# A change to a kernel

A Trainium2 kernel in Tile. Each change is traced through the code before it is run; then its result is given, and at the end why.

## The inputs

From the reference program:

~~~python
D_MODEL = 1024
BATCH = 1
SEQ = 512
DEPTH = 1
SB_HEADS = 8
SB_HEAD_DIM = 64
SB_WIDTH = SB_HEADS * SB_HEAD_DIM
MLA_HEADS = 8
MLA_NOPE_DIM = 64
MLA_ROPE_DIM = 32
MLA_V_DIM = 64
MLA_Q_RANK = 384
MLA_KV_RANK = 256
MLA_QK_DIM = MLA_NOPE_DIM + MLA_ROPE_DIM
MLA_WIDTH = MLA_HEADS * MLA_V_DIM
ROPE_THETA = 10000.0
Q_BLOCK = 128
N_GROUPS = 4
EXPERTS_PER_GROUP = 8
N_EXPERTS = N_GROUPS * EXPERTS_PER_GROUP
TOP_K_IN_GROUP = 2
D_EXPERT = 256
DEEPNORM_ALPHA = (2.0 * DEPTH) ** 0.25
DEEPNORM_BETA = (8.0 * DEPTH) ** -0.25
LN_EPS = 1e-5
RMS_EPS = 1e-6
IN_SPLITS = (SB_WIDTH, SB_WIDTH, SB_WIDTH, MLA_Q_RANK, MLA_KV_RANK, MLA_ROPE_DIM, D_MODEL, D_MODEL)
IN_COLS = sum(IN_SPLITS)
N_MOD = 6
kernel_name = "hybrid_sb_mla_hmoe_deepnorm_adaln"
~~~

## The kernel

This version passes the check below. Parts that the changes do not touch are left out, as marked.

~~~python
import math
from collections import deque
from contextlib import ExitStack
import concourse.bass as bass
import concourse.tile as tile
from concourse import mybir
from concourse.bass import ds
from concourse.bass_types import dram_disjoint_views
from concourse.masks import make_identity
from concourse._compat import with_exitstack
F32 = mybir.dt.float32
F32R = mybir.dt.float32r
BF16 = mybir.dt.bfloat16
I32 = mybir.dt.int32
# ... lines 15 to 17 left out
AX = mybir.AxisListType
PSUM = bass.MemoryType.PSUM
DRAM = bass.MemoryType.DRAM
P = 128
D = 1024
S = 512
NT = S // P
KD = D // P
H = 8
HP = H // 2
NE = 32
DE = 256
CAP = 64
NSLOT = 2 * S
NPAD = NSLOT + 64
NF, NTL = 6, 3
YO = 14 * 192 + 2 * 128 + 8 * 96 + 8 * 64
NOVR = 640
NY = YO + NOVR
# ... lines 37 to 40 left out
ALPHA = 2.0 ** 0.25
# ... lines 42 to 50 left out
def tile_layer(ctx: ExitStack, tc: tile.TileContext, x, c, positions, w_ada, b_ada, w_in, mla_q_norm_g, w_q_up,
# ... lines 52 to 55 left out
    PE, ACT, DVE, POOL, SP = nc.tensor, nc.scalar, nc.vector, nc.gpsimd, nc.sync
    def gran(tag, shape, dtype=F32, name=None):
        return mp.tile([P] + shape, dtype, name=name or tag, tag=tag, bufs=1)
# ... lines 59 to 65 left out
    def tmp(tag, shape, dtype=F32, name=None):
        return mp.tile([P] + shape, dtype, name=name or tag, tag=tag, bufs=2)
# ... lines 68 to 70 left out
    cp = ctx.enter_context(tc.tile_pool(name="cp", bufs=1))
    mp = ctx.enter_context(tc.tile_pool(name="mp", bufs=1))
    dr = ctx.enter_context(tc.tile_pool(name="dr", bufs=1, space=DRAM))
# ... lines 74 to 76 left out
    ident = cp.tile([P, P], F32, name="ident")
# ... lines 78 to 92 left out
    POOL.affine_select(triu, triu, [[1, P]], ALU.is_gt, 0.0, base=0, channel_multiplier=-1)
    onesb = cp.tile([P, P], BF16, name="onesb")
    POOL.memset(onesb, 1.0)
    onesf = cp.tile([P, P], F32, name="onesf")
# ... lines 97 to 106 left out
        u.row = row_
        row_ += P * u.ntl
    units = [pairs[0], pairs[1], pairs[2], quads[0], pairs[3], quads[1], pairs[4], pairs[5], pairs[6], pairs[7], quads[2], quads[3]]
    Ys = dr.tile([2 * S, D], F32, name="Ys")
    Yv = dr.tile([NOVR, D], F32, name="Yv")
    zero = [(y, lo) for y, n in ((Ys, 2 * S), (Yv, NOVR)) for lo in range(0, n, P)]
    def zero_fill(n):
        for y, lo in zero[:n]:
# ... lines 115 to 129 left out
    ps = tc.tile_pool(name="ps", bufs=1, space=PSUM)
    ps_ = ps.__enter__()
    def pt(tag, bufs, name):
        return ps_.tile([P, 512], F32, tag=tag, bufs=bufs, name=name)
# ... lines 134 to 164 left out
    rtx = cp.tile([P, 1280], F32, name="rtx")
# ... lines 166 to 198 left out
        ACT.activation(part(uh, j), px, AF.Identity, bias=sh1c[:, j:j + 1], scale=s1c[:, j:j + 1])
# ... lines 200 to 204 left out
        lo = tmp("wlo", [768], F32R, "w1l")
# ... lines 206 to 215 left out
    class Queue:
# ... lines 217 to 220 left out
        def ahead(self, i, ns=2):
            for n in range(i, min(i + 1 + ns, len(self.items))):
                it = self.items[n]
# ... lines 224 to 226 left out
            for n in range(i, min(i + ns, len(self.items))):
                it = self.items[n]
# ... lines 229 to 427 left out
    def split_kr():
        raw = raws["kr"]
        ext = raw[:, :, P:256]
        for lo, a, n in ((0, 0, 32), (32, 0, 32), (64, 0, 32), (96, 16, 16), (112, 0, 16)):
# ... lines 432 to 443 left out
    for i, key, off, lo, n in ((3, "d3", 0, C_KVD, 256), (4, "d3", P, C_KVD, 256), (0, "d0", 0, C_QD, 256), (1, "d0", P, C_QD, 256), (2, "d2", 0, C_QD + 256, P)):
# ... lines 445 to 453 left out
    with tc.manual_schedule(engines={mybir.EngineType.Activation}):
        fq.until("k3")
        ACT.activation(rtab, ang, AF.Sin, scale=rc[:, 2:3])
# ... lines 457 to 502 left out
    def attention(score, v, oh, ol, npull, lag, before=None):
# ... lines 504 to 523 left out
    def weights_sb(z, W):
        be = tmp("be", [512], F32, "be")
        al = tmp("al", [512], F32, "al")
# ... lines 527 to 649 left out
    def score_mla(h, i):
# ... lines 651 to 654 left out
        st = mp.tile([P, 4], F32, name="st", tag="st", bufs=4)
# ... lines 656 to 677 left out
    gate1, gate2 = gate[:, 0, :], gate[:, 1, :]
# ... lines 679 to 691 left out
    wg = rt2[:, 320:640].rearrange("p (k n) -> p k n", n=40)
# ... lines 693 to 722 left out
    xhd = dr.tile([S, D], F32, name="xhd")
    xnd = dr.tile([S // 2, D], F32, name="xnd")
# ... lines 725 to 746 left out
    stats = {}
    for t in range(NT):
        stats[t] = cp.tile([P, 2, 6], F32, name=f"stats{t}")
# ... lines 750 to 756 left out
        hi, lo = wo[nh, k // 4]
        mh, ml = mixh[:, k, t * P:(t + 1) * P], mixl[t // 2][:, k, (t % 2) * P:(t % 2 + 1) * P]
        for n, (u_, w_) in enumerate(((mh, hi), (ml, hi), (mh, lo))):
# ... lines 760 to 762 left out
    etags = ["B2", "B3", "G3", "G0", "G1", "W0", "raw", "raw", "R4", "R5", "W1", "B0", "Q1", "G2", "B1"]
    NG = len(etags)
    egran = {}
# ... lines 766 to 772 left out
    def gran_tile(i):
        sl = i % NG
        if sl not in egran:
# ... lines 776 to 778 left out
    def load_gran(i, eng=None):
# ... lines 780 to 782 left out
        sl = i % NG
        gran_tile(i)
        kw = {}
        if eng is not None:
            if ("n", e) not in gval:
                gval["n", e] = SP.value_load(cni[0:1, e:e + 1], min_val=0, max_val=S)
            kw = dict(cond=gval["n", e] > 0)
        if e < NF:
            wsel = lambda w_, k: w_[0, e].rearrange("(p k) f -> p k f", k=k)
        else:
            if ("e", e) not in gval:
                gval["e", e] = SP.value_load(eid[0:1, e:e + 1], min_val=0, max_val=NE - 1)
            er = gval["e", e]
            wsel = lambda w_, k: w_[0][ds(er, 1)].rearrange("a (p k) f -> (a p) k f", k=k)
        if q < 2:
            t = egran[sl].rearrange("p (s k f) -> p s k f", s=2, k=4)
            for s_, w_ in enumerate((w_exp_gate, w_exp_up)):
                SP.dma_start(t[:, s_], wsel(w_, KD)[:, 4 * q:4 * q + 4, :], **kw)
        else:
            t = egran[sl].rearrange("p (k d) -> p k d", k=2)
            SP.dma_start(t, wsel(w_exp_down, 2), **kw)
        ew[e, q] = t
    for nh, kh in ((0, 0), (0, 1), (1, 0), (1, 1)):
        fq.add("wo", load_wo(nh, kh), lambda: 0, lambda w: iter(()))
    fq.until("ymla")
    for nh, kh in ((0, 0), (0, 1)):
        load_wo(nh, kh)() if ("wo", nh, kh) not in raws else None
        split_wo(nh, kh)
    a4 = [pt(t, 2, f"o{n}") for n, t in enumerate(("z", "z", "t", "t"))]
# ... lines 812 to 814 left out
    for k in range(KD):
        if k == 4:
            split_wo(1, 0)
            lng1 = gran("W1", [2, D], F32, "lng1")
# ... lines 819 to 821 left out
            for n, v in enumerate((ln1_g, ln1_b)):
                SP.dma_start(lng1[:, n], v[0].partition_broadcast(P))
            ACT.activation(lng1, lng1, AF.Copy, scale=ALPHA)
# ... lines 825 to 833 left out
    for lo, us in ((0, pairs), (16, quads[0:3]), (28, quads[3:4])):
        POOL.iota(rtab_s[:, lo:lo + len(us) * us[0].nb], [[384, len(us)], [us[0].r, us[0].nb]], base=us[0].row, channel_multiplier=0,
                  allow_small_or_imprecise_dtypes=True)
    iot = cp.tile([P, P], F32, name="iot")
    POOL.iota(iot, [[1, P]], base=0, channel_multiplier=0, allow_small_or_imprecise_dtypes=True)
    pcol = cp.tile([P, 1], F32, name="pcol")
    POOL.iota(pcol, [[0, 1]], base=0, channel_multiplier=1, allow_small_or_imprecise_dtypes=True)
    kc = cp.tile([P, 36], F32, name="kc")
    for o, v in ((kc[:, 0:32], iot[:, 0:32]), (kc[:, 32:33], pcol)):
        POOL.tensor_scalar(o, v, -32768.0, float(NF) * 32768.0, ALU.mult, ALU.add)
        POOL.tensor_scalar(o, o, 0.0, None, ALU.max)
        POOL.tensor_tensor(o, o, v, ALU.subtract)
    POOL.tensor_copy(kc[:, 33:34], pcol)
    pcol1 = kc[:, 32:33]
    tcon = cp.tile([P, 8], F32, name="tcon")
    for t in range(NT):
        POOL.memset(tcon[:, 2 * t:2 * t + 2], float(P * t))
    mv = cp.tile([P, NT, 4], F32, name="mv")
# ... lines 852 to 860 left out
    def norm1(t):
        r = xr[t // 2][:, t % 2, :]
        m = mv[:, t, :]
        DVE.bn_aggr(m[:, 0:2], stats[t])
        ACT.activation(m[:, 2:3], m[:, 1:2], AF.Sqrt, bias=epsr[:, 1:2])
        DVE.reciprocal(m[:, 2:3], m[:, 2:3])
        DVE.scalar_tensor_tensor(m[:, 3:4], m[:, 0:1], -1.0, m[:, 2:3], ALU.mult, ALU.mult)
        DVE.scalar_tensor_tensor(c2, cs0, m[:, 3:4], cs1, ALU.mult, ALU.add)
    def norm1_out(t):
        r = xr[t // 2][:, t % 2, :]
        m = mv[:, t, :]
        v = tmp("wlo", [D], F32, "xh")
        ACT.activation(v.rearrange("p (k q) -> p k q", k=KD), r.rearrange("p (q k) -> p k q", k=KD), AF.Identity,
                       bias=m[:, 3:4], scale=m[:, 2:3])
        POOL.dma_start(xhd[t * P:(t + 1) * P, :], v)
        if t < 2:
            ACT.activation(r, r, AF.Identity, bias=m[:, 3:4], scale=m[:, 2:3])
    def norm1_affine(t):
        r = xr[t // 2][:, t % 2, :]
        for n, op in ((0, ALU.mult), (1, ALU.add)):
            DVE.tensor_tensor(r, r, lng1[:, n], op)
        POOL.dma_start(xnd[t * P:(t + 1) * P, :], r)
    def affine_t(dst, src, tag, name):
        for hh in range(2):
            px = pt(tag, 2, name)
            for k in range(4):
                PE.transpose(px[:, k * P:(k + 1) * P], src[:, (hh * 4 + k) * P:(hh * 4 + k + 1) * P], ident)
            for k in range(4):
                kk = hh * 4 + k
                if hh:
                    ACT.activation(dst(kk), px[:, k * P:(k + 1) * P], AF.Identity, bias=vc[:, 1, kk:kk + 1], scale=vc[:, 0, kk:kk + 1])
                else:
                    DVE.tensor_scalar(dst(kk), px[:, k * P:(k + 1) * P], vc[:, 0, kk:kk + 1], vc[:, 1, kk:kk + 1], ALU.mult, ALU.add)
    vTs, pls = {}, {}
    def route_half(t, hh):
        r = xr[t // 2][:, t % 2, :]
        if hh == 0:
            vTs[t] = tmp("whi", [KD, P], F32, "vT")
            pls[t] = pt("t", 2, "pl")
        px = pt("z", 2, "pu")
        for k in range(4):
            PE.transpose(px[:, k * P:(k + 1) * P], r[:, (hh * 4 + k) * P:(hh * 4 + k + 1) * P], ident)
        pv = px.rearrange("p (k n) -> p k n", k=4)
        DVE.tensor_copy(vTs[t][:, 4 * hh:4 * hh + 2, :], pv[:, 0:2])
        ACT.copy(vTs[t][:, 4 * hh + 2:4 * hh + 4, :], pv[:, 2:4])
        for k in range(4 * hh, 4 * hh + 4):
            PE.matmul(pls[t][:, 0:40], vTs[t][:, k, :], wg[:, k, :], start=(k == 0), stop=(k == KD - 1))
    def route(t):
        L = Lg[:, t, :]
        DVE.scalar_tensor_tensor(L, pls[t][:, 0:40], mv[:, t, 2:3], c2, ALU.mult, ALU.add)
# ... lines 911 to 913 left out
        DVE.tensor_scalar(ixf[:, t, 0:4], iot[:, 0:4], ixf[:, t, 0:1], NEG, ALU.not_equal, ALU.mult)
        el = L[:, 8:40].rearrange("p (g e) -> p g e", g=4)
        DVE.tensor_tensor(el, el, ixf[:, t, 0:4].unsqueeze(2).to_broadcast([P, 4, 8]), ALU.add)
# ... lines 917 to 919 left out
        for j in range(2):
            DVE.tensor_scalar(A[:, t, j, :], iot[:, 0:32], ixf[:, t, j:j + 1], None, ALU.is_equal)
# ... lines 922 to 925 left out
    ah = {t: pt("fil", 2, "oh") for t in range(2)}
# ... lines 927 to 929 left out
    for t in range(NT):
        a = ah[t] if t < 2 else pt("fil", 2, "oh")
# ... lines 932 to 950 left out
    with tc.manual_schedule(engines={mybir.EngineType.Pool}):
        norm1_out(NT - 1)
        POOL.memset(gran_tile(13)[0:1, 0:1], 0.0)
    def count(*ts):
        for t in ts:
# ... lines 956 to 963 left out
    with tc.manual_schedule(engines={mybir.EngineType.DVE}):
# ... lines 965 to 967 left out
        DVE.tensor_tensor(cnt[:, 1, :], cnt[:, 1, :], cnt[:, 0, :], ALU.subtract)
        DVE.tensor_scalar(cnt[:, 1, 2:32], cnt[:, 1, 2:32], cnt[:, 0, 1:2], None, ALU.subtract)
        rk = cp.tile([P, NT, 32], F32, name="rk")
        DVE.tensor_tensor(rk, prk[:, 0:128].rearrange("p (t e) -> p t e", t=NT), cnt[:, 1, :].unsqueeze(1).to_broadcast([P, NT, 32]), ALU.add)
        DVE.tensor_scalar(rk[:, :, 1], prk[:, 0:128].rearrange("p (t e) -> p t e", t=NT)[:, :, 1], -1.0, float(NSLOT - 1), ALU.mult, ALU.add)
        posf = cp.tile([P, NT, 2], F32, name="posf")
        pm_ = ring("w")[:, 0:2 * P].rearrange("p (t j e) -> p t j e", t=NT, j=2)
        DVE.tensor_tensor(pm_, A, rk.unsqueeze(2).to_broadcast([P, NT, 2, 32]), ALU.mult)
        DVE.reduce_sum(posf, pm_, axis=AX.X)
# ... lines 977 to 980 left out
        DVE.tensor_scalar(hlf[:, 0, :], hlf[:, 0, :], MAGIC, None, ALU.subtract)
        DVE.scalar_tensor_tensor(hlf[:, 1, :], hlf[:, 0, :], -float(P), pf8, ALU.mult, ALU.add)
        lo1 = tmp("al", [8, P], BF16, "lo1")
        DVE.tensor_tensor(lo1, iot.unsqueeze(1).to_broadcast([P, 8, P]), hlf[:, 1, :].unsqueeze(2).to_broadcast([P, 8, P]), ALU.is_equal)
        hi1 = cp.tile([P, 8, 3, 8], BF16, name="hi1")
        DVE.tensor_tensor(hi1[:, :, 0, :], iot[:, 0:8].unsqueeze(1).to_broadcast([P, 8, 8]), hlf[:, 0, :].unsqueeze(2).to_broadcast([P, 8, 8]), ALU.is_equal)
        DVE.tensor_scalar(hi1[:, :, 1, :], hi1[:, :, 0, :], pcol, None, ALU.mult)
        DVE.tensor_tensor(hi1[:, :, 2, :], hi1[:, :, 0, :], tcon.unsqueeze(2).to_broadcast([P, 8, 8]), ALU.mult)
# ... lines 989 to 992 left out
        gidx = cp.tile([P, 8], I32, name="gidx")
        gidx_at = DVE.tensor_tensor(gidx, gif[:, 0, :], gif[:, 1, :], ALU.add).ins
    fl = cp.tile([1, 16], I32, name="fl")
    posy = cp.tile([P, NT, 2], F32, name="posy")
    row0 = identb.bitcast(F32)[:, 0:32]
    yo = onesf.rearrange("p (a e) -> p a e", a=4)
    ks = ring("sc")
    k32 = ks[0:32].rearrange("p (a e) -> p a e", e=32)
    row = lambda ap, n: ap.unsqueeze(1).to_broadcast([32, n, 32])
    col = lambda ap, n: ap.unsqueeze(2).to_broadcast([32, n, 32])
    i32 = ident[0:32, 0:32]
    cols = kc[0:32]
    with tc.issue_after(gidx_at), tc.manual_schedule(engines={mybir.EngineType.DVE}):
        DVE.scalar_tensor_tensor(ks[:, 0:32], cnt[:, 0, :], 32.0, kc[:, 0:32], ALU.mult, ALU.add)
        DVE.tensor_tensor(k32[:, 1:3], cnt[0:32], row(i32, 2), ALU.mult)
        DVE.reduce_sum(cols[:, 34:36], k32[:, 1:3], axis=AX.X)
        DVE.tensor_scalar(cols[:, 32:33], cols[:, 34:35], 32.0, cols[:, 32:33], ALU.mult, ALU.add)
        DVE.tensor_scalar(k32[:, 3], k32[:, 0], cols[:, 32:33], None, ALU.is_gt)
        DVE.reduce_sum(cols[:, 0:1], k32[:, 3], axis=AX.X)
        DVE.tensor_scalar(k32[:, 4], iot[0:32, 0:32], cols[:, 0:1], None, ALU.is_equal)
        DVE.tensor_tensor(k32[:, 5:8], row(k32[:, 4], 3), col(cols[:, 33:36], 3), ALU.mult)
        PE.matmul(prk[:, 256:352], onesf[0:32], k32[:, 5:8], start=True, stop=True)
        DVE.tensor_tensor(k32[:, 8], k32[:, 4], rtab_s, ALU.mult)
        DVE.reduce_sum(cols[:, 1:2], k32[:, 8], axis=AX.X)
        DVE.tensor_tensor(k32[:, 8], i32, cols[:, 1:2].to_broadcast([32, 32]), ALU.mult)
        PE.matmul(prk[:, 352:384], onesf[0:32], k32[:, 8], start=True, stop=True)
        by_slot = prk[:, 256:352].rearrange("p (a e) -> p a e", a=3)
        DVE.tensor_copy(cni, by_slot[:, 1])
        DVE.tensor_reduce(fl[:, 0:8], cni[0:1, 0:16].rearrange("p (u b) -> p u b", b=2), AX.X, ALU.max)
        DVE.tensor_reduce(fl[:, 8:12], cni[0:1, 16:32].rearrange("p (u b) -> p u b", b=4), AX.X, ALU.max)
        DVE.tensor_copy(eid, by_slot[:, 0])
        for t in range(NTL):
            for lo, hi, r in ((0, 16, 64), (16, 32, 32)):
                DVE.tensor_scalar(sti[:, t, lo:hi], by_slot[:, 2, lo:hi], float(r * t), float(NSLOT), ALU.add, ALU.min)
        DVE.tensor_copy(row0, prk[:, 352:384])
    def y_rows():
        y2 = gate1[:, 0:512].rearrange("p (a t e) -> p a t e", a=4, t=NT)
        DVE.tensor_scalar(pcol1, pcol, 1.0, None, ALU.add)
        bc = lambda ap: ap.unsqueeze(1).to_broadcast([P, NT, 32])
        rk3, sel_, pm_ = y2[:, 0], y2[:, 1], y2[:, 2:4]
        DVE.tensor_scalar(yo[:, 0, :], cnt[:, 0, :], float(-CAP * NTL), 0.0, ALU.add, ALU.max)
        DVE.tensor_tensor_scan(yo[:, 1, :], yo[:, 0, :], yo[:, 0, :], 0.0, ALU.add, ALU.bypass)
        DVE.tensor_tensor(yo[:, 1, :], yo[:, 1, :], yo[:, 0, :], ALU.subtract)
        DVE.tensor_scalar(yo[:, 1, :], yo[:, 1, :], float(YO - CAP * NTL), None, ALU.add)
        DVE.tensor_scalar(yo[:, 3, :], row0, float(quads[0].row), None, ALU.is_ge)
        DVE.tensor_scalar(yo[:, 2, :], yo[:, 3, :], -32.0, 64.0, ALU.mult, ALU.add)
        DVE.tensor_scalar(yo[:, 3, :], yo[:, 3, :], 32.0, 64.0, ALU.mult, ALU.add)
        DVE.tensor_tensor(rk3, rk, bc(cnt[:, 1, :]), ALU.subtract)
        DVE.tensor_scalar(rk3[:, :, 1], rk[:, :, 1], -1.0, float(NSLOT - 1), ALU.mult, ALU.add)
        DVE.tensor_tensor(sel_, rk3, bc(yo[:, 2, :]), ALU.is_ge)
        DVE.tensor_tensor(pm_[:, 0], rk3, bc(yo[:, 2, :]), ALU.subtract)
        DVE.tensor_tensor(pm_[:, 0], pm_[:, 0], bc(yo[:, 2, :]), ALU.is_ge)
        DVE.tensor_tensor(pm_[:, 0], pm_[:, 0], sel_, ALU.add)
        DVE.tensor_tensor(pm_[:, 0], pm_[:, 0], bc(yo[:, 3, :]), ALU.mult)
        DVE.tensor_tensor(yo[:, 3, :], row0, yo[:, 1, :], ALU.subtract)
        DVE.tensor_tensor(pm_[:, 0], pm_[:, 0], bc(yo[:, 3, :]), ALU.add)
        DVE.tensor_scalar(sel_, rk3, float(CAP * NTL), None, ALU.is_lt)
        DVE.tensor_tensor(sel_, sel_, pm_[:, 0], ALU.mult)
        DVE.tensor_tensor(rk3, rk3, bc(yo[:, 1, :]), ALU.add)
        DVE.tensor_tensor(rk3, rk3, sel_, ALU.add)
        for j in range(2):
            DVE.tensor_tensor(pm_[:, j], A[:, :, j, :], rk3, ALU.mult)
            DVE.reduce_sum(posy[:, :, j], pm_[:, j], axis=AX.X)
    yix = msk_mla.bitcast(I32)[:, 0:NYT]
    yhl = msk_mla.bitcast(F32)[:, 40:56].rearrange("p (a n) -> p a n", a=2)
    trow = msk_mla.bitcast(F32)[:, 56:64]
    def y_index():
        p8 = posy.rearrange("p t j -> p (t j)")
        POOL.iota(trow.rearrange("p (t j) -> p t j", j=2), [[P, NT], [S, 2]], base=0, channel_multiplier=0, allow_small_or_imprecise_dtypes=True)
        DVE.tensor_scalar(yhl[:, 0, :], p8, 1.0 / P, -0.49609375, ALU.mult, ALU.add)
        DVE.tensor_scalar(yhl[:, 0, :], yhl[:, 0, :], MAGIC, None, ALU.add)
        DVE.tensor_scalar(yhl[:, 0, :], yhl[:, 0, :], MAGIC, None, ALU.subtract)
        DVE.scalar_tensor_tensor(yhl[:, 1, :], yhl[:, 0, :], -float(P), p8, ALU.mult, ALU.add)
        lo = gate1[:, 512:1024].bitcast(BF16).rearrange("p (n m) -> p n m", n=8)
        DVE.tensor_tensor(lo, iot.unsqueeze(1).to_broadcast([P, 8, P]), yhl[:, 1, :].unsqueeze(2).to_broadcast([P, 8, P]), ALU.is_equal)
        hi = gate1[:, 0:8 * NYT].bitcast(BF16).rearrange("p (n a c) -> p n a c", n=8, a=2)
        DVE.tensor_tensor(hi[:, :, 1, :], iot[:, 0:NYT].unsqueeze(1).to_broadcast([P, 8, NYT]), yhl[:, 0, :].unsqueeze(2).to_broadcast([P, 8, NYT]), ALU.is_equal)
        DVE.tensor_scalar(hi[:, :, 0, :], hi[:, :, 1, :], pcol1, None, ALU.mult)
        DVE.tensor_tensor(hi[:, :, 1, :], hi[:, :, 1, :], trow.unsqueeze(2).to_broadcast([P, 8, NYT]), ALU.mult)
        return lo, hi
    def y_index_out(lo, hi):
# ... lines 1074 to 1077 left out
        yf = gate1[:, 320:320 + 2 * NYT].rearrange("p (a n) -> p a n", a=2)
        DVE.tensor_scalar(yf[:, 0], px3[:, 0], 0.5, float(4 * NY), ALU.is_lt, ALU.mult)
        DVE.scalar_tensor_tensor(yf[:, 1], px3[:, 0], -1.0, yf[:, 0], ALU.add, ALU.add)
        DVE.tensor_tensor(yix, px3[:, 1], yf[:, 1], ALU.add)
    XAB = [gran(t, [4, NPAD], F32, f"X{t}") for t in ("RA", "RB")]
    for t in XAB:
        POOL.memset(t[:, :, NSLOT:NPAD], 0.0)
    xgs = {}
    def gather(*ns):
        for n in ns:
            xgs[n] = tmp("wlo" if n > 3 else "whi", [D], F32, "xg")
            POOL.indirect_dma_start(out=xgs[n], out_offset=None, in_=xhd[:, :],
                                    in_offset=bass.IndirectOffsetOnAxis(ap=gidx[:, n:n + 1], axis=0),
                                    bounds_check=S - 1, oob_is_err=False)
    def gathered(tags, *ns):
        for n in ns:
            affine_t(lambda k: XAB[k // 4][:, k % 4, n * P:(n + 1) * P], xgs[n], tags[n % len(tags)], "pxg")
    wt = cp.tile([P, NT, 7], F32, name="wt")
    eg = cp.tile([P, NT, 4], F32, name="eg")
    def combine_weights():
        DVE.tensor_tensor(eg, Lg[:, :, 0:4], gm[:, :, 0:1].to_broadcast([P, NT, 4]), ALU.subtract)
        ACT.activation(eg, eg, AF.Exp)
        DVE.reduce_sum(wt[:, :, 0], eg, axis=AX.X)
        DVE.tensor_tensor(wt[:, :, 1], em[:, :, 1], em[:, :, 0], ALU.subtract)
# ... lines 1102 to 1104 left out
        DVE.reciprocal(wt[:, :, 5], wt[:, :, 4])
        DVE.tensor_tensor(wt[:, :, 6], wt[:, :, 5], wt[:, :, 2], ALU.mult)
    w12 = (wt[:, :, 5], wt[:, :, 6])
    NOV, TOV, OV0 = 12, 5, CAP * NTL
    NB = 32 * TOV
    ov = cp.tile([P, NOV, 4], F32, name="ov")
    ovi = cp.tile([1, NOV, 2], I32, name="ovi")
    ovn = cp.tile([1, 1], I32, name="ovn")
    pq = posf[:, 0, :]
    with tc.issue_after(gidx_at):
        DVE.tensor_scalar(pq[:, 0:1], pcol, -2.0, float(CAP - 1), ALU.mult, ALU.add)
        DVE.memset(pq[:, 1:2], 1.0)
    ovt = gate1[:, 0:5 * 32 * TOV].rearrange("p (a e k) -> p a e k", a=5, e=32)
    def overflow_list():
        over = ovt
        for k in range(TOV):
            lim = float(OV0 + CAP * k)
            DVE.tensor_scalar(over[:, 0, :, k], cnt[:, 0, :], lim, None, ALU.is_gt)
            DVE.tensor_scalar(over[:, 2, :, k], cnt[:, 1, :], lim, None, ALU.add)
            DVE.memset(over[:, 2, 1, k:k + 1], float(NSLOT - CAP) - lim)
            DVE.tensor_scalar(over[:, 3, :, k], cnt[:, 0, :], lim, None, ALU.subtract)
            DVE.tensor_scalar(over[:, 4, :, k], yo[:, 1, :], lim - YO, None, ALU.add)
        has = over[:, 0].rearrange("p e k -> p (e k)")
        at = over[:, 1].rearrange("p e k -> p (e k)")
        DVE.tensor_tensor_scan(at, has, has, 0.0, ALU.add, ALU.bypass)
        DVE.tensor_copy(ovn, at[0:1, NB - 1:NB])
        DVE.tensor_tensor(at, at, has, ALU.mult)
    def overflow_item(j):
        over = ovt
        mp_ = tmp("al", [2, 32, TOV], F32, "mp_")
        mm, pr = mp_[:, 0], mp_[:, 1]
        DVE.tensor_scalar(mm, over[:, 1], float(j + 1), None, ALU.is_equal)
        for q, v in enumerate((iot[:, 0:32].unsqueeze(2).to_broadcast([P, 32, TOV]), over[:, 2], over[:, 3], over[:, 4])):
            DVE.tensor_tensor(pr, mm, v, ALU.mult)
            DVE.reduce_sum(ov[:, j, q:q + 1], pr, axis=AX.XY)
    MS = {mybir.EngineType.Pool, mybir.EngineType.SP, mybir.EngineType.PE}
    pgu, phT, py1 = [None] * 3, None, []
    xT, hs, hT, ys = {}, {}, {}, {}
    def xcopy(n, t):
        if n >= len(units) or t >= units[n].ntl:
            return
        u = units[n]
        if n == 0:
            xt = (rings["w"][0], rtx[:, 0:1024], rings["sc"][0])[t]
            xt = (xt.rearrange("p a n -> p (a n)") if t != 1 else xt).rearrange("p (k r) -> p k r", k=KD)
            for b in range(2):
                lo = NSLOT - (t + 1) * u.r if b else t * u.r
                for hh in range(2):
                    o, i = xt[:, 4 * hh:4 * hh + 4, u.r * b:u.r * (b + 1)], XAB[hh][:, :, lo:lo + u.r]
                    (ACT.copy if hh else DVE.tensor_copy)(o, i[:, :, ::-1] if b else i)
            xT[u, t] = xt
            return
        xt = tmp("wlo" if t else "whi", [KD, P], F32, f"xT{t}")
        eng = ACT if t else DVE
        for b, e in enumerate(u.es):
            o = eng.value_load(sti[0:1, t, e:e + 1], min_val=0, max_val=NSLOT)
            for hh in range(2):
                (ACT.copy if eng is ACT else eng.tensor_copy)(xt[:, 4 * hh:4 * hh + 4, u.r * b:u.r * (b + 1)], XAB[hh][:, :, ds(o, u.r)])
        xT[u, t] = xt
    def gate_up(u, t, ps_t, ks=range(KD)):
        for k in ks:
            for b, e in enumerate(u.es):
                rows = slice(u.r * b, u.r * (b + 1))
                PE.matmul(ps_t[rows, :], xT[u, t][:, k, rows], ew[e, k // 4][:, :, k % 4, :], start=(k == 0), stop=(k == KD - 1))
    def act_h(u, t, ps_t):
        if t >= u.ntl:
            return
        if t < 2:
            hs[u, t] = tmp("al", [2, DE], F32, "sl")
        sl = hs[u, min(t, 1)][:, t // 2, :]
        ACT.activation(sl, ps_t[:, 0:DE], AF.Silu)
        DVE.tensor_tensor(sl, ps_t[:, DE:2 * DE], sl, ALU.mult)
    def h_tr(u, t):
        o = 256 if t == 1 else 0
        h = hs[u, min(t, 1)][:, t // 2, :].rearrange("p (q k) -> p k q", k=2)
        for k in range(2):
            PE.transpose(phT[:, o + k * P:o + (k + 1) * P], h[:, k, :], ident)
    def h_copy(u, t):
        if t >= u.ntl:
            return
        o = 256 if t == 1 else 0
        if t < 2:
            hT[u, t] = tmp("be", [2, 2, P], F32, "hT")
        DVE.tensor_copy(hT[u, min(t, 1)][:, t // 2], phT[:, o:o + 256].rearrange("p (k n) -> p k n", k=2))
    def down(u, t, pys, nhs=(0, 1)):
        for nh in nhs:
            for k in range(2):
                for b, e in enumerate(u.es):
                    rows = slice(u.r * b, u.r * (b + 1))
                    PE.matmul(pys[nh][rows, :], hT[u, min(t, 1)][:, t // 2, k, rows],
                              ew[e, 2][:, k, nh * 512:(nh + 1) * 512], start=(k == 0), stop=(k == 1))
    yb = [rings["w"][0].rearrange("p a n -> p (a n)"), rings["sc"][0].rearrange("p a n -> p (a n)"), rtx[:, 0:1024]]
    def y_evac(u, t, pys):
        if t < u.ntl:
            y = yb[t]
            for nh in range(2):
                cols_ = slice(nh * 512, (nh + 1) * 512)
                DVE.tensor_tensor(y[:, cols_], pys[nh], gate2[:, cols_], ALU.mult)
    Yt = dram_disjoint_views(Ys, NYT)
    def scatter(y, c):
        POOL.indirect_dma_start(out=Yt[c][:, :], out_offset=bass.IndirectOffsetOnAxis(ap=yix[:, c:c + 1], axis=0), in_=y, in_offset=None,
                                bounds_check=2 * S - 1, oob_is_err=False)
    def y_store(u, ts):
        for t in ts:
            if t < u.ntl:
                scatter(yb[t], u.row // P + t)
    def tiles(u, f, run, t=1):
        if t < u.ntl:
            with tc.If(f > u.r * t):
                run(t)
# ... lines 1215 to 1259 stand in the diff
            combine_weights()
        ACT.activation(warm, warm, AF.Silu)
        gather(0, 7, 1, 6)
        gathered("tz", 0, 7)
        xcopy(0, 0)
        ps0 = pt("fil", 2, "pgu0")
        gate_up(units[0], 0, ps0, range(2))
        gather(2, 5)
        gathered("tz", 1, 6)
        load_after(14)
        gather(3, 4)
        xcopy(0, 1)
        xcopy(0, 2)
        gate_up(units[0], 0, ps0, range(2, 5))
        pgu[1:3] = pt("av", 1, "pgu1"), pt("fil", 2, "pgu2")
        phT = pt("m", 1, "phT")
        for t in (pgu[1], pgu[2], phT):
            DVE.memset(t, 0.0)
        gathered("tz", 2, 5)
        gate_up(units[0], 0, ps0, range(5, KD))
        act_h(units[0], 0, ps0)
        fs = {}
        def more_tiles(n, q=(0, 1)):
            u = units[n]
            if u.ntl > 1:
                if n not in fs:
                    fs[n] = PE.value_load(fl[0:1, u.fl:u.fl + 1], min_val=0, max_val=S)
                tiles(u, fs[n], lambda t: gate_up(u, t, pgu[t], range(4 * q[0], 4 * q[-1] + 4)))
            for i in range(q[0] * u.nb, (q[-1] + 1) * u.nb):
# ... lines 1289 to 1291 left out
                act_h(u, 2, pgu[2])
        more_tiles(0)
        gathered("tz", 3)
        h_tr(units[0], 0)
        h_copy(units[0], 0)
        gathered("tz", 4)
        py1 = [pt("t", 2, f"py1_{n}") for n in range(2)]
        for t in range(3):
            xcopy(1, t)
        for t in py1:
            DVE.memset(t, 0.0)
        start.__exit__(None, None, None)
        for n, u in enumerate(units):
            more = n + 1 < len(units)
            un = units[n + 1] if more else None
            pipe = n > 0 and more and u.nb == 2 and un.nb == 2
            if pipe:
                ps0 = pt("fil", 2, "pgu0")
                gate_up(un, 0, ps0, range(4))
                h_tr(u, 0)
                h_copy(u, 0)
                gate_up(un, 0, ps0, range(4, KD))
                act_h(un, 0, ps0)
            if n not in fs:
                more_tiles(n)
            f = fs.get(n)
            if not more:
                last = tc.manual_schedule(engines={mybir.EngineType.DVE, mybir.EngineType.Activation})
                last.__enter__()
# ... lines 1321 to 1337 stand in the diff
            h_copy(u, 1)
            h_copy(u, 2)
            down(u, 0, py0, (1,))
            y_evac(u, 0, py0)
            if more and n:
                y_store(u, (0,))
            tiles(u, f, lambda t: down(u, t, py1 if t == 1 else pgu[1:3]))
            y_evac(u, 1, py1)
            y_evac(u, 2, pgu[1:3])
            if n == 0:
                y_rows()
                lohi = y_index()
            if n == 1:
                overflow_list()
            if 2 <= n < 2 + NOV // 2:
                overflow_item(2 * n - 4)
                overflow_item(2 * n - 3)
            for i in range(u.nb):
# ... lines 1356 to 1369 stand in the diff
                    more_tiles(1)
                    y_index_out(*lohi)
# ... lines 1372 to 1383 stand in the diff
            e.tensor_tensor(rs[t].rearrange("p (q k) -> p q k", k=KD), xv[:, t % 2, :].rearrange("p (k q) -> p q k", k=KD),
# ... lines 1385 to 1437 stand in the diff
        for t in range(NT):
            gt = gran(etags[10 + t], [2, D], F32, f"gt{t}")
            for j in range(2):
                SP.dma_start(gt[:, j, :], Ys[j * S + t * P:j * S + (t + 1) * P, :])
            gts.append(gt)
# ... lines 1443 to 1521 stand in the diff
        "w_router_expert", "b_router_expert", "w_exp_gate", "w_exp_up", "w_exp_down", "ln2_g", "ln2_b"]
def rope_constants():
    import numpy as np
    inv = (1.0 / (10000.0 ** (np.arange(0, 32, 2, dtype=np.float32) / np.float32(32.0)))).astype(np.float32)
    r = np.zeros((P, 4), np.float32)
    for p in range(P):
        r[p, 0] = inv[p % 16]
        r[p, 1] = 0.0 if p >= 96 else math.pi / 2
        r[p, 2] = -1.0 if 96 <= p < 112 else 1.0
        r[p, 3] = 0.0 if p >= 96 else 0.25
    return r
_OUTS = [((1, 512, 1024), "float32")]
def kernel(**inputs):
    import numpy as _np
    import concourse.bacc as _bacc
    from concourse.bass_utils import run_bass_kernel_spmd as _run
    nc = _bacc.Bacc("TRN2", target_bir_lowering=False, num_devices=1)
    arrays, args = {}, []
    for name in _INS + ["rope_const"]:
        a = rope_constants() if name == "rope_const" else _np.ascontiguousarray(inputs[name])
        arrays[f"in_{name}_dram"] = a
        args.append(nc.dram_tensor(f"in_{name}_dram", a.shape, mybir.dt.from_np(a.dtype), kind="ExternalInput").ap())
    for i, (shape, dtype) in enumerate(_OUTS):
        dt = mybir.dt.from_np(_np.dtype(dtype))
        args.append(nc.dram_tensor(f"out_{i}_dram", shape, dt, kind="ExternalOutput").ap())
    with tile.TileContext(nc) as tc:
        tile_layer(tc, *args)
    r = _run(nc, [arrays], core_ids=[0])
    got = tuple(r.results[0][f"out_{i}_dram"] for i in range(len(_OUTS)))
    return got[0]
~~~

## The check

Each version is built for the chip and then run in the instruction-level simulator with its race detector on. The run must end, and the outputs must be finite and agree with the reference within bounds. A version can fail by a data race, a semaphore race, a deadlock, NaN or inf, wrong values, a read of memory that it has not written, or a refusal by the build. The simulator fills memory that was never written with NaN and refuses most reads of bytes that still belong to an earlier tile. Tile gives a tile its slot at its first write; tiles of one tag take their slots in the order in which the code first writes them, while other ready work may be reordered; a deadlock over slots is found when the kernel is built.

## Change 1, to the kernel above

~~~diff
--- before.py
+++ after.py
@@ -1215,45 +1215,91 @@
                 tiles(u, f, run, t + 1)
     lng1, xv, *axr = (egran[i].rearrange("p (a d) -> p a d", a=2) for i in (6, 8, 7, 9))
     lng2 = [rtx[:, 0:D], None]
-    lrow, pick = [], cp.tile([36, 4], F32R, name="pick")
+    lr16 = rtx[0:16, 1024:1280]
+    acol = cp.tile([16, 1], F32, name="acol")
     def norm_rows():
-        raw = tmp("wlo", [D], F32, "lraw")
-        DVE.memset(raw[0:36], 0.0)
-        for lo in (0, 32):
-            for i, v in enumerate((ln2_g, ln2_b, ln1_g, ln1_b)):
-                POOL.dma_start(raw[lo + i:lo + i + 1], v)
-        lrow.append(raw)
-    def split_rows():
-        raw = lrow[0]
-        lrow[0] = tmp("wlo", [D], F32R, "lrow")
-        DVE.tensor_copy(lrow[0][0:36], raw[0:36])
-        DVE.tensor_tensor(lrow[0][32:36], raw[32:36], lrow[0][32:36].bitcast(F32), ALU.subtract)
-        DVE.tensor_tensor(pick, ident[0:36, 0:4], ident[0:36, 32:36], ALU.add)
+        for i, v in enumerate((ln2_g, ln2_b, ln1_g, ln1_b)):
+            SP.dma_start(lr16[4 * i:4 * i + 4], v[0].rearrange("(c n) -> c n", c=4))
+    def scale_rows():
+        DVE.reduce_sum(acol, ident[0:16, 8:16], axis=AX.X)
+        DVE.tensor_scalar(acol, acol, ALPHA - 1.0, 1.0, ALU.mult, ALU.add)
+        DVE.tensor_scalar(lr16, lr16, acol, None, ALU.mult)
     selw = gate1.rearrange("p (a t n) -> p a t n", a=2, t=NT)
-    def select_rows():
+    def select_rows(a):
         u, one = units[-1], rk.rearrange("p t e -> p (t e)")
-        POOL.tensor_scalar(onesf, iot, float(u.row), None, ALU.add)
-        for a in range(u.ntl):
-            if a:
-                POOL.tensor_scalar(onesf, onesf, float(P), None, ALU.add)
+        if a < u.ntl:
+            POOL.tensor_scalar(onesf, iot if a == 0 else onesf, float(u.row if a == 0 else P), None, ALU.add)
             for t in range(NT):
                 POOL.tensor_scalar(selw[:, a, t], onesf, posy[:, t, 0:1], w12[0][:, t:t + 1], ALU.is_equal, ALU.mult)
                 POOL.tensor_scalar(one, onesf, posy[:, t, 1:2], w12[1][:, t:t + 1], ALU.is_equal, ALU.mult)
                 POOL.tensor_tensor(selw[:, a, t], selw[:, a, t], one, ALU.add)
+    sel_ = []
+    dg = gate1.rearrange("p (t j n) -> p t j n", t=NT, j=2)
     def select_tr():
+        sel_.append(tmp("wlo", [2, NT, P], F32, "sely"))
         for a in range(units[-1].ntl):
             pse = pt("z", 2, "pse")
             for t in range(NT):
                 PE.transpose(pse[:, t * P:(t + 1) * P], selw[:, a, t], ident)
-            ACT.copy(sel_y[:, a].rearrange("p t n -> p (t n)"), pse)
-    sel_y = egran[1][:, D:2 * D].rearrange("p (a t n) -> p a t n", a=2, t=NT)
-    dg = egran[1][:, 0:D].rearrange("p (t j n) -> p t j n", t=NT, j=2)
-    def broadcast(v, dst, scale):
+            ACT.copy(sel_[0][:, a].rearrange("p t n -> p (t n)"), pse)
+    def diagonals():
+        for t in range(NT):
+            for j in range(2):
+                DVE.tensor_scalar(dg[:, t, j, :], ident, w12[j][:, t:t + 1], None, ALU.mult)
+    def broadcast(v, dst):
         for h in range(2):
             pb = pt("z", 2, "pb")
-            PE.matmul(pb, pick[:, v:v + 1].to_broadcast([36, P]), lrow[0][0:36, h * 512:(h + 1) * 512], start=True, stop=True)
-            ACT.activation(dst[:, h * 512:(h + 1) * 512], pb, AF.Copy, scale=scale)
-    with tc.manual_schedule(engines=MS):
+            for q in range(2):
+                r = 4 * v + 2 * h + q
+                PE.matmul(pb[:, q * 256:(q + 1) * 256], ident[0:16, r:r + 1].to_broadcast([16, P]), lr16, start=True, stop=True)
+            ACT.copy(dst[:, h * 512:(h + 1) * 512], pb)
+    def overflow():
+        total = nc.values_load(ovn[0:1, 0:1], min_val=0, max_val=NOV)
+        with tc.If(total > 0):
+            with tc.For_i(0, total) as it:
+                oe = SP.value_load(ovi[0:1, ds(it, 1), 0], min_val=0, max_val=NE - 1)
+                orow = POOL.value_load(ovi[0:1, ds(it, 1), 1], min_val=0, max_val=NSLOT)
+                wg, wu = (egran[i].rearrange("p (k f) -> p k f", k=KD) for i in (6, 7))
+                wd = egran[8].rearrange("p (k d) -> p k d", k=2)
+                for t, w_, n in ((wg, w_exp_gate, KD), (wu, w_exp_up, KD), (wd, w_exp_down, 2)):
+                    SP.dma_start(t, w_[0][ds(oe, 1)].rearrange("a (p k) f -> (a p) k f", k=n))
+                xt = tmp("al", [KD, 64], F32, "xto")
+                for hh in range(2):
+                    POOL.tensor_copy(xt[:, 4 * hh:4 * hh + 4, :], XAB[hh][:, :, ds(orow, 64)])
+                oix = mp.tile([P, 4], F32, name="oix", tag="st", bufs=4)
+                oii = mp.tile([P, 1], I32, name="oii", tag="st", bufs=4)
+                DVE.tensor_scalar(oix[:, 0:1], pq[:, 1:2], ov[:, ds(it, 1), 0], None, ALU.is_equal)
+                DVE.scalar_tensor_tensor(oix[:, 3:4], pq[:, 0:1], oix[:, 0:1], pcol, ALU.mult, ALU.add)
+                DVE.tensor_scalar(oix[:, 0:1], oix[:, 3:4], ov[:, ds(it, 1), 2], None, ALU.is_lt)
+                DVE.tensor_scalar(oix[:, 1:2], oix[:, 3:4], ov[:, ds(it, 1), 3], float(-4 * NY), ALU.add, ALU.add)
+                DVE.tensor_tensor(oix[:, 2:3], oix[:, 1:2], oix[:, 0:1], ALU.mult)
+                DVE.tensor_scalar(oii, oix[:, 2:3], float(4 * NY), None, ALU.add)
+                pg = pt("fil", 2, "pgo")
+                for n, w_ in enumerate((wg, wu)):
+                    for k in range(KD):
+                        PE.matmul(pg[0:64, n * DE:(n + 1) * DE], xt[:, k, :], w_[:, k, :], start=(k == 0), stop=(k == KD - 1))
+                sl = tmp("al", [2, DE], F32, "slo")
+                ACT.activation(sl[0:64, 0, :], pg[0:64, 0:DE], AF.Silu)
+                DVE.tensor_tensor(sl[0:64, 1, :], pg[0:64, DE:2 * DE], sl[0:64, 0, :], ALU.mult)
+                ph = pt("z", 2, "pho")
+                for k in range(2):
+                    PE.transpose(ph[:, k * 64:(k + 1) * 64], sl[0:64, 1, :].rearrange("p (q k) -> p k q", k=2)[:, k, :], ident[0:64, 0:64])
+                hto = tmp("be", [2, 64], F32, "hto")
+                DVE.tensor_copy(hto, ph[:, 0:P].rearrange("p (k n) -> p k n", k=2))
+                yo = yb[0]
+                for nh in range(2):
+                    py = pt("z", 2, "pyo")
+                    for k in range(2):
+                        PE.matmul(py[0:64, :], hto[:, k, :], wd[:, k, nh * 512:(nh + 1) * 512], start=(k == 0), stop=(k == 1))
+                    DVE.tensor_tensor(yo[0:64, nh * 512:(nh + 1) * 512], py[0:64], gate2[0:64, nh * 512:(nh + 1) * 512], ALU.mult)
+                POOL.indirect_dma_start(out=Yv[:, :], out_offset=bass.IndirectOffsetOnAxis(ap=oii[0:64], axis=0), in_=yo[0:64], in_offset=None,
+                                        bounds_check=NOVR - 1, oob_is_err=False)
+            for i in range(NOVR // P):
+                yo = yb[1]
+                SP.dma_start(yo, Yv[i * P:(i + 1) * P, :])
+                scatter(yo, YO // P + i)
+    with ExitStack() as order:
+        order.enter_context(tc.manual_schedule(engines=MS))
         start = tc.manual_schedule(engines={mybir.EngineType.DVE, mybir.EngineType.Activation})
         start.__enter__()
         with tc.issue_after(gidx_at):
@@ -1321,17 +1367,16 @@
             if n > 0 and not pipe:
                 h_tr(u, 0)
                 h_copy(u, 0)
-            if n == len(units) - 1:
-                for t in range(NT):
-                    for j in range(2):
-                        DVE.tensor_scalar(dg[:, t, j, :], ident, w12[j][:, t:t + 1], None, ALU.mult)
-                select_tr()
             xcopy(n + 2, 0)
-            if n == len(units) - 2:
-                split_rows()
             if n > 0:
                 xcopy(n + 1, 1)
                 xcopy(n + 1, 2)
+            if n == len(units) - 2:
+                select_tr()
+                lng2[1] = tmp("whi", [D], F32, "lng2")
+                broadcast(0, lng2[0])
+                broadcast(1, lng2[1])
+                diagonals()
             py0 = [pt("z", 2, f"py0_{n}") for n in range(2)]
             down(u, 0, py0, (0,))
             tiles(u, f, lambda t: h_tr(u, t))
@@ -1356,14 +1401,18 @@
                 load_gran(u.g0 + 2 * u.nb + NG + i, SP)
             if more and n:
                 y_store(u, (1, 2))
+            if n == len(units) - 2:
+                order.close()
+                overflow()
+                order.enter_context(tc.manual_schedule(engines=MS))
+                SP.dma_start(axr[0], xnd.rearrange("(t p) d -> p t d", p=P))
+                SP.dma_start(xv, xhd[256:512, :].rearrange("(t p) d -> p t d", p=P))
             if more and not pipe:
                 ps0 = pt("fil", 2, "pgu0")
+                gate_up(un, 0, ps0, range(4))
                 if n == len(units) - 2:
-                    lng2[1] = tmp("whi", [D], F32, "lng2")
-                for k in range(4):
-                    gate_up(un, 0, ps0, (k,))
-                    if n == len(units) - 2:
-                        broadcast(k, (lng2[0], lng2[1], lng1[:, 0], lng1[:, 1])[k], 1.0 if k < 2 else ALPHA)
+                    for v in range(2):
+                        broadcast(2 + v, lng1[:, v])
                 gate_up(un, 0, ps0, range(4, KD))
                 act_h(un, 0, ps0)
                 if n == 0:
@@ -1372,12 +1421,11 @@
                     y_store(u, (0, 1, 2))
             if n == 2 + NOV // 2:
                 DVE.tensor_copy(ovi, ov[0:1, :, 0:2])
-            if n == len(units) - 2:
-                SP.dma_start(axr[0], xnd.rearrange("(t p) d -> p t d", p=P))
-                SP.dma_start(xv, xhd[256:512, :].rearrange("(t p) d -> p t d", p=P))
-            if n == 3 + NOV // 2:
+            if n == 1:
                 norm_rows()
-                select_rows()
+                scale_rows()
+            if 2 + NOV // 2 <= n < 4 + NOV // 2:
+                select_rows(n - 2 - NOV // 2)
         hc = [slice(h * 512, (h + 1) * 512) for h in range(2)]
         rs = [axr[t // 2][:, t % 2, :] for t in range(NT)]
         def scaled(e, t):
@@ -1385,53 +1433,7 @@
                             lng1[:, 0].rearrange("p (q k) -> p q k", k=KD), ALU.mult)
             for h in (1, 0):
                 e.tensor_tensor(rs[t][:, hc[h]], rs[t][:, hc[h]], lng1[:, 1, hc[h]], ALU.add)
-        scaled(DVE, 2)
         last.__exit__(None, None, None)
-    total = nc.values_load(ovn[0:1, 0:1], min_val=0, max_val=NOV)
-    with tc.If(total > 0):
-        with tc.For_i(0, total) as it:
-            oe = SP.value_load(ovi[0:1, ds(it, 1), 0], min_val=0, max_val=NE - 1)
-            orow = POOL.value_load(ovi[0:1, ds(it, 1), 1], min_val=0, max_val=NSLOT)
-            wg = gran(etags[2], [KD, DE], F32, "wgo")
-            wu = gran(etags[3], [KD, DE], F32, "wuo")
-            wd = gran(etags[4], [2, D], F32, "wdo")
-            for t, w_, n in ((wg, w_exp_gate, KD), (wu, w_exp_up, KD), (wd, w_exp_down, 2)):
-                SP.dma_start(t, w_[0][ds(oe, 1)].rearrange("a (p k) f -> (a p) k f", k=n))
-            xt = tmp("whi", [KD, 64], F32, "xto")
-            for hh in range(2):
-                POOL.tensor_copy(xt[:, 4 * hh:4 * hh + 4, :], XAB[hh][:, :, ds(orow, 64)])
-            oix = mp.tile([P, 4], F32, name="oix", tag="st", bufs=4)
-            oii = mp.tile([P, 1], I32, name="oii", tag="st", bufs=4)
-            DVE.tensor_scalar(oix[:, 0:1], pq[:, 1:2], ov[:, ds(it, 1), 0], None, ALU.is_equal)
-            DVE.scalar_tensor_tensor(oix[:, 3:4], pq[:, 0:1], oix[:, 0:1], pcol, ALU.mult, ALU.add)
-            DVE.tensor_scalar(oix[:, 0:1], oix[:, 3:4], ov[:, ds(it, 1), 2], None, ALU.is_lt)
-            DVE.tensor_scalar(oix[:, 1:2], oix[:, 3:4], ov[:, ds(it, 1), 3], float(-4 * NY), ALU.add, ALU.add)
-            DVE.tensor_tensor(oix[:, 2:3], oix[:, 1:2], oix[:, 0:1], ALU.mult)
-            DVE.tensor_scalar(oii, oix[:, 2:3], float(4 * NY), None, ALU.add)
-            pg = pt("fil", 2, "pgo")
-            for n, w_ in enumerate((wg, wu)):
-                for k in range(KD):
-                    PE.matmul(pg[0:64, n * DE:(n + 1) * DE], xt[:, k, :], w_[:, k, :], start=(k == 0), stop=(k == KD - 1))
-            sl = tmp("al", [2, DE], F32, "slo")
-            ACT.activation(sl[0:64, 0, :], pg[0:64, 0:DE], AF.Silu)
-            DVE.tensor_tensor(sl[0:64, 1, :], pg[0:64, DE:2 * DE], sl[0:64, 0, :], ALU.mult)
-            ph = pt("fil", 2, "pho")
-            for k in range(2):
-                PE.transpose(ph[:, k * 64:(k + 1) * 64], sl[0:64, 1, :].rearrange("p (q k) -> p k q", k=2)[:, k, :], ident[0:64, 0:64])
-            hto = tmp("be", [2, 64], F32, "hto")
-            DVE.tensor_copy(hto, ph[:, 0:P].rearrange("p (k n) -> p k n", k=2))
-            yo = tmp("wlo", [D], F32, "yo")
-            for nh in range(2):
-                py = pt("m", 1, "pyo")
-                for k in range(2):
-                    PE.matmul(py[0:64, :], hto[:, k, :], wd[:, k, nh * 512:(nh + 1) * 512], start=(k == 0), stop=(k == 1))
-                DVE.tensor_tensor(yo[0:64, nh * 512:(nh + 1) * 512], py[0:64], gate2[0:64, nh * 512:(nh + 1) * 512], ALU.mult)
-            POOL.indirect_dma_start(out=Yv[:, :], out_offset=bass.IndirectOffsetOnAxis(ap=oii[0:64], axis=0), in_=yo[0:64], in_offset=None,
-                                    bounds_check=NOVR - 1, oob_is_err=False)
-        for i in range(NOVR // P):
-            yo = tmp("wlo", [D], F32, "yv")
-            SP.dma_start(yo, Yv[i * P:(i + 1) * P, :])
-            scatter(yo, YO // P + i)
     ALL = MS | {mybir.EngineType.DVE, mybir.EngineType.Activation}
     with tc.manual_schedule(engines=ALL):
         gts = []
@@ -1443,79 +1445,74 @@
         ACT.activation(warm, dg[0:1, 0, 0, 0:1], AF.Sqrt, scale=0.0)
         sums = {(t, h): pt(b, n, "sums") for h, bs in ((0, (("fil", 2), ("fil", 2), ("m", 1), ("t", 2))),
                                                        (1, (("av", 1), ("z", 2), ("z", 2), ("t", 2)))) for t, (b, n) in enumerate(bs)}
+        for t in (2, 3):
+            scaled(POOL, t)
+        def add_x(t):
+            PE.matmul(sums[t, 1], ident, rs[t][:, hc[1]], start=True, stop=False)
         def add_sel(t, h, a=0):
-            PE.matmul(sums[t, h], sel_y[:, a, t], yb[a][:, hc[h]], start=(h == 0 and a == 0), stop=(h == 0))
-        def add_sel1(h, ts=range(NT)):
-            tiles(units[-1], fs[len(units) - 1], lambda a: [add_sel(t, h, a) for t in ts])
+            PE.matmul(sums[t, h], sel_[0][:, a, t], yb[a][:, hc[h]], start=(h == 0 and a == 0), stop=(h == 0))
+        def add_sel1(t):
+            tiles(units[-1], fs[len(units) - 1], lambda a: [add_sel(t, h, a) for h in range(2)])
+        def add_dg(t):
+            for j in range(2):
+                PE.matmul(sums[t, 1], dg[:, t, j, :], gts[t][:, j, hc[1]], start=False, stop=(j == 1))
+        def base(t):
+            DVE.tensor_tensor(sums[t, 0], rs[t][:, hc[0]], sums[t, 0], ALU.add)
         def add_y(t, j):
-            for h in range(2):
-                if h:
-                    PE.matmul(sums[t, h], dg[:, t, j, :], gts[t][:, j, hc[h]], start=False, stop=(j == 1))
-                else:
-                    o = rs[t][:, hc[h]]
-                    DVE.scalar_tensor_tensor(o, gts[t][:, j, hc[h]], w12[j][:, t:t + 1], o, ALU.mult, ALU.add)
-        def src(t, h):
-            return sums[t, h] if h else rs[t][:, hc[h]]
+            DVE.scalar_tensor_tensor(sums[t, 0], gts[t][:, j, hc[0]], w12[j][:, t:t + 1], sums[t, 0], ALU.mult, ALU.add)
         def moments(t):
             for h in range(2):
-                DVE.bn_stats(stats[t][:, h, :], src(t, h))
+                DVE.bn_stats(stats[t][:, h, :], sums[t, h])
             DVE.bn_aggr(mv[:, t, 0:2], stats[t])
             ACT.activation(mv[:, t, 2:3], mv[:, t, 1:2], AF.Sqrt, bias=epsr[:, 1:2])
         def scales(t):
             m = mv[:, t, :]
             DVE.reciprocal(m[:, 2:3], m[:, 2:3])
             DVE.scalar_tensor_tensor(m[:, 3:4], m[:, 0:1], -1.0, m[:, 2:3], ALU.mult, ALU.mult)
-        def normed(t, h):
-            ACT.activation(rs[t][:, hc[h]], src(t, h), AF.Identity, bias=mv[:, t, 3:4], scale=mv[:, t, 2:3])
-        def gain(e, t, h):
-            o = rs[t][:, hc[h]]
-            e.tensor_tensor(o, o, lng2[0][:, hc[h]], ALU.mult)
+        def normed(t, h, o):
+            ACT.activation(o, sums[t, h], AF.Identity, bias=mv[:, t, 3:4], scale=mv[:, t, 2:3])
+        def gain(e, t, h, i):
+            e.tensor_tensor(rs[t][:, hc[h]], i, lng2[0][:, hc[h]], ALU.mult)
         def shift(e, t, h):
             o = rs[t][:, hc[h]]
             e.tensor_tensor(o, o, lng2[1][:, hc[h]], ALU.add)
-        scaled(POOL, NT - 1)
-        def add_x(t):
-            PE.matmul(sums[t, 1], ident, rs[t][:, hc[1]], start=True, stop=False)
         add_x(0)
-        add_x(1)
         for t in range(NT):
             add_sel(t, 0)
-        add_sel1(0)
-        def base(t):
-            if t > 1:
+            if t:
                 add_x(t)
             add_sel(t, 1)
-            DVE.tensor_tensor(rs[t][:, hc[0]], rs[t][:, hc[0]], sums[t, 0], ALU.add)
-        for t in range(2):
-            base(t)
-            add_sel1(1, (t,))
+            add_sel1(t)
+            add_dg(t)
+        base(0)
         for t in range(NT):
-            for j in range(2):
-                add_y(t, j)
-            if t + 2 < NT:
-                base(t + 2)
-                add_sel1(1, (t + 2,))
+            add_y(t, 0)
+            if t:
+                scales(t - 1)
+                normed(t - 1, 0, sums[t - 1, 0])
+                dve1 = t == NT - 1
+                normed(t - 1, 1, sums[t - 1, 1] if dve1 else rs[t - 1][:, hc[1]])
+            add_y(t, 1)
+            if t + 1 < NT:
+                base(t + 1)
             moments(t)
             if t:
-                gain(DVE, t - 1, 0)
-                gain(POOL, t - 1, 1)
+                gain(DVE, t - 1, 0, sums[t - 1, 0])
+                if dve1:
+                    gain(DVE, t - 1, 1, sums[t - 1, 1])
+                else:
+                    gain(POOL, t - 1, 1, rs[t - 1][:, hc[1]])
                 for h in range(2):
                     shift(POOL, t - 1, h)
                 SP.dma_start(out[0][(t - 1) * P:t * P, :], rs[t - 1])
-            if t < NT - 1:
-                scales(t)
-                for h in range(2):
-                    normed(t, h)
         t = NT - 1
-        o = rs[t][:, hc[0]]
-        DVE.scalar_tensor_tensor(o, o, mv[:, t, 0:1], lng2[0][:, hc[0]], ALU.subtract, ALU.mult)
-        scales(t)
-        normed(t, 1)
-        DVE.scalar_tensor_tensor(o, o, mv[:, t, 2:3], lng2[1][:, hc[0]], ALU.mult, ALU.add)
-        SP.dma_start(out[0][t * P:, hc[0]], o)
-        gain(DVE, t, 1)
-        shift(DVE, t, 1)
-        SP.dma_start(out[0][t * P:, hc[1]], rs[t][:, hc[1]])
+        for h in range(2):
+            o = rs[t][:, hc[h]]
+            DVE.scalar_tensor_tensor(o, sums[t, h], mv[:, t, 0:1], lng2[0][:, hc[h]], ALU.subtract, ALU.mult)
+            if h == 0:
+                DVE.reciprocal(mv[:, t, 2:3], mv[:, t, 2:3])
+            DVE.scalar_tensor_tensor(o, o, mv[:, t, 2:3], lng2[1][:, hc[h]], ALU.mult, ALU.add)
+            SP.dma_start(out[0][t * P:, hc[h]], o)
     ps.__exit__(None, None, None)
 _INS = ["x", "c", "positions", "w_ada", "b_ada", "w_in", "mla_q_norm_g", "w_q_up", "mla_kv_norm_g", "w_kv_up",
         "w_branch_sb", "w_branch_mla", "w_out", "ln1_g", "ln1_b", "w_router_group", "b_router_group",
~~~

### Trace

1. Hunks in order.
- H1a: `lrow`/`pick` give way to `lr16 = rtx[0:16, 1024:1280]` and `acol`. Four SP DMAs fill `lr16`, and `scale_rows` multiplies it.
- H1b: `select_rows(a)` is split per tile a and writes `selw` in `gate1`.
- H1c: `sel_y` becomes a "wlo" tile, `dg` moves from `egran[1]` into `gate1`, and `diagonals()` is new.
- H1d: `broadcast` runs two fp32 matmuls of 256 columns per "z" tile.
- H1e: the overflow block becomes `overflow()`. It uses `egran[6..8]`, "al" for `xt`, "z" for `ph`/`py`, and `yb[0]`/`yb[1]`. `ExitStack` holds the manual schedule.
- H2: at n=10, `select_tr`, `lng2[1]` ("whi"), broadcasts 0 and 1, and `diagonals` run before `down`.
- H3: at n=10, `overflow()` and the `axr[0]`/`xv` loads run after `y_store`; broadcasts 2 and 3 write `lng1`.
- H4: `norm_rows`/`scale_rows` move to n=1, `select_rows` to n=8 and 9.
- H5: `scaled(DVE, 2)` and the old overflow block are removed.
- H6: the final sums stay in PSUM, updated in place by DVE and ACT.

2. `lr16`. Row 4i+c holds chunk c (256 values) of vector i, and 16×256 fp32 fits columns 1024:1280. `yb[2]`, `lng2[0]` and the xT copy use only `rtx[:, 0:1024]`, so they are disjoint from it. The row sum of `ident[0:16, 8:16]` is 1 for rows 8–15, so `acol` is ALPHA for ln1_g and ln1_b and 1 for ln2, matching the old scale argument. Some earlier users of columns 1024:1280 lie in left-out lines.

3. `broadcast`. r=4v+2h+q lands at columns h·512+q·256, which is chunk 2h+q. For v=3, h=1, q=1, r is 15, the last row. Both matmuls carry `start=True` on one bank. The Trainium skill, "PSUM — Partial Sum Buffer", states that such a start clears bits and not data, so the q=0 half survives for `ACT.copy`. Both operands start at partition 0 with K=16.

4. Does `gate1` get overwritten while still needed? `ovt` (columns 0:800) is last read by `overflow_item(11)` at n=7 (2·7−3=11). `select_rows(0)` at n=8 writes columns 0:512, and `select_rows(1)` at n=9 writes 512:1024 if `ntl` is 2. The a=1 call adds P to `onesf`, which has no printed writer between the two calls. At n=10 `select_tr` reads `selw` before `diagonals` overwrites it as `dg`; this is one tile, so the write-after-read is tracked. `overflow()` reads `ov`, `ovi`, `pq` and `pcol`, none of them in `gate1`. `ovi` is written at n=8, ahead of n=10.

5. `lng2[0]` is `rtx[:, 0:1024]`, the same bytes as `yb[2]`, and is now written at n=10 before `y_evac(u, 2)`. The row iota steps all pairs by 384 = 128·3 from `us[0].row`, and `quads[0:3]` by the same 384. YO = 2688+256+768+512 = 4224 = 33 tiles. Eight pairs at 3 tiles give 24, which leaves 9 for four quads.
Suppose quads 0 and 1 take 3 tiles each by the stride. Then 3 remain for `quads[2]` and `quads[3]`.
`selw` has a=2, so `quads[3].ntl` ≤ 2.

6. The split in step 5 is tested against the terms of YO. 14·192 + 2·128 means seven pairs with 3 tiles and one pair with 2: 23 tiles. 8·96 means two quads with 3 tiles, and 8·64 two quads with 2 tiles: 10 tiles. The total is 33, so step 5's count of 24 was wrong. The separate iota base for `quads[3:4]` fits `quads[2]` having 2 tiles. With `ntl`=2, `if t < u.ntl` skips `y_evac(u, 2)` for units 10 and 11, and `lng2[0]` survives. Unit 9's store from `yb[2]` comes earlier and is ordered on the same tile.

7. "wlo" slots (bufs=2). At n=9: `xcopy(10,1)` makes A, and `xcopy(10,2)` returns. At n=10: `xcopy(11,1)` makes B, and `sely` needs A's slot. A is read by `gate_up(u10, 1)` inside `more_tiles(10)`, which is written above `select_tr`. The slot frees without a cycle, and no later "wlo" tile is printed.

8. "whi" slots. X10 = xT(10,0) is made at n=8 and X11 = xT(11,0) at n=9. `lng2[1]` needs X10's slot. Its reader `gate_up(un, 0)` ran at the end of n=9, since `pipe` is false before a quad. Moving `xto` off "whi" avoids a third live tile there.

9. "al" inside `overflow()`. `xt` and `sl` take both slots, so `hs[u10, 0]` and `hs[u10, 1]` must be released; their `h_tr` readers precede the block. `act_h(u11, 0)` comes after the block. `xt` is 8·64·4 = 2 KiB, like `sl`. The "be" tiles of unit 10 are finished by `down`.

10. PSUM inside `overflow()`. `pg` is "fil", where `pgu[2]` holds one slot until its last access. The other slot was unit 10's `ps0`, released by `act_h` at n=9, so `pg` finds a free slot. `ph` moved to "z", so no second "fil" slot is required. The "z" order is `ph`, `py`, `py`: the second `py` waits for `ph`, which the `hto` copy releases. `py0` was evacuated before the block.

11. Do `egran[6..8]` hold weights still needed? With three granules per expert, 32 experts give indices 0–95. Unit 11 uses 84–95, which mod 15 gives slots 9–14 and 0–5. Unit 10 uses 72–83, slots 12–14 and 0–8. Slots 6–8 are therefore unit 10's, spent after its `down`, and unit 11 does not reuse them. The loads of `axr[0]` (slot 7) and `xv` (slot 8) and the `lng1` broadcast (slot 6) all follow `overflow()`. `g0` is defined in left-out lines.

12. `yb[0]` and `yb[1]` as staging. Unit 10's `y_store` scatters precede the block on the same tiles, and unit 11's `y_evac` follows it. The `Ys` reads into `gts` come later still. The targets of `scatter` come from `yix`, written at n=0. The block is gated by `total > 0`.

13. `axr[1]` is slot 9, which unit 11 reads as weights. `scaled(POOL, t)` for t=2, 3 writes it after the loop and reads `xv` and `lng1`, both filled at n=10. `add_x(2)` and `add_x(3)` come later in the code.

14. Accumulation. For each t, `sums[t,1]` gets `add_x` with start, then `add_sel(t,1)`, the conditional a=1 term, and two `add_dg`. For t=0 `add_x(0)` precedes the loop. `sums[t,0]` starts at a=0, and its a=1 term has no start, so on the chip it adds. The tags give fil 2, m 1, t 2, av 1, z 2: eight tiles in eight banks. All matmuls precede `base(0)`, so no matmul follows a DVE write.

15. Operand legality. `base`, `add_y`, `gain` and the final op each have one PSUM tensor input, the limit that the Trainium skill, "PSUM — Partial Sum Buffer", gives for VectorE, and the writes are fp32. POOL's `gain` (t−1 = 0, 1) reads `rs`, which is SBUF. For t−1=2, `dve1` sends the PSUM read to DVE. `shift` touches only SBUF.

16. Values. Trip t=1: `scales(0)` follows `moments(0)`, `normed(0,0)` works in place, and `normed(0,1)` writes `rs[0]` half 1 after `add_x(0)` read it. `base(t+1)` precedes `moments(t+1)`. Last tile: (x−mean)·g, one reciprocal at h=0, then ·rstd + b, which holds for both halves.

17. Weighing. No printed line yields a certain fault. The riskiest new access is the early write of `lng2[0]` over `yb[2]`, closed by `if t < u.ntl` with two-tile quads. Next is the loop block placed among live tiles, whose slot needs close in steps 9–11. The version is expected to pass.

Verdict before the run: it passes the check (chance of passing: 66 in 100).

### Result

The version passed the check. It also gave the right result on a Trainium2 chip.

## Why change 1 passed

A near version deadlocked:

~~~text
DeadlockException: Deadlock detected!
Tile pyo_7524 (needed by I-7454, BassTileConditionalBlock from kernel.py::1258) is waiting for a slot of tag 'm' of pool 'ps' (bufs=1); all of that tag's slots are held by phT_4092.
If the tiles on a line above must be live at the same time, raise bufs= for their tag or give some of them another tag.
  line 1541, in kernel: with tile.TileContext(nc) as tc:
~~~

From that version to this one (the hunks that bear on the fault; 2 others are left out):

~~~diff
--- before.py
+++ after.py
@@ -1282,5 +1282,5 @@
                 ACT.activation(sl[0:64, 0, :], pg[0:64, 0:DE], AF.Silu)
                 DVE.tensor_tensor(sl[0:64, 1, :], pg[0:64, DE:2 * DE], sl[0:64, 0, :], ALU.mult)
-                ph = pt("fil", 2, "pho")
+                ph = pt("z", 2, "pho")
                 for k in range(2):
                     PE.transpose(ph[:, k * 64:(k + 1) * 64], sl[0:64, 1, :].rearrange("p (q k) -> p k q", k=2)[:, k, :], ident[0:64, 0:64])
@@ -1289,5 +1289,5 @@
                 yo = yb[0]
                 for nh in range(2):
-                    py = pt("m", 1, "pyo")
+                    py = pt("z", 2, "pyo")
                     for k in range(2):
                         PE.matmul(py[0:64, :], hto[:, k, :], wd[:, k, nh * 512:(nh + 1) * 512], start=(k == 0), stop=(k == 1))
~~~

The change moves `overflow()` from after the unit loop to inside it, at `n == len(units) - 2`, so its PSUM tiles need slots while tiles of the loop are still live. `phT = pt("m", 1, "phT")` holds the only slot of tag 'm', and `h_tr` writes it again for the last unit, after the block.

The near version kept `py = pt("m", 1, "pyo")`. The message names that pair: pyo_7524 waits for a slot of tag 'm' (bufs=1), held by phT_4092. The rule comes from the message: tiles of one tag that are live together need as many slots. The same line stands in the passing kernel, where the block came after the loop and after the last reader of `phT`, `h_copy`.

The line that keeps it right is `py = pt("z", 2, "pyo")`. Unit 10's `py0` tiles were read by `y_evac` before the block. `ph` is freed by the `hto` copy, so `ph`, `py`, `py` rotate through two slots. Whether moving `ph` to "z" matters is not shown: the message does not name it, and the last reader of `pg`, the `DVE.tensor_tensor` into `sl`, precedes the first write of `ph`. That case alone is not run, nor is the effect of `order.close()` alone.

The trace in hindsight. Step 10 decided it: the "z" order `ph`, `py`, `py` and the freed `py0`. It never named `phT` on tag 'm', the holder that the move of `py` avoids, and step 17 ranked this place second.

Step 5 is false in "Eight pairs at 3 tiles give 24": seven pairs of 3 and one of 2 give 23, as step 6 corrected. Step 6 is itself false in "Unit 9's store from `yb[2]`": unit 9 is `pairs[7]`, and with all pairs stepped by 384 rows the pair of 2 tiles is the last one, so the last such store is unit 8's; it too comes before the write of `lng2[0]`, and the conclusion stands.

Step 6 inferred `ntl` of the last two quads from the terms of `YO`. Step 11 assumed `g0`, and steps 2 and 7 rested partly on left-out lines. The pass is consistent with these inferences on the test's inputs; whether `total > 0` held there is not shown.

To carry over. When a block that allocates tiles is moved into a loop, list for each tag it uses the tiles that are named both before and after the new place, and check that `bufs` leaves free slots for the block's own tiles; a `bufs=1` tag held across the block deadlocks at build if a tile of the block's own needs a slot of it.
